# A change to a kernel

A Trainium2 kernel in raw Bass for eight cores. Each change is traced through the code before it is run; then its result is given, and at the end why.

## The inputs

From the reference program:

~~~python
D_MODEL = 1024
BATCH = 8
SEQ = 4096
DEPTH = 2
HEAD_DIM = 64
ATTN_GROUPS = ((128, 1), (512, 4), (2048, 16))
HEADS_PER_GROUP = 4
N_ATTN_HEADS = HEADS_PER_GROUP * len(ATTN_GROUPS)
ATTN_WIDTH = N_ATTN_HEADS * HEAD_DIM
ATTN_OUT_WIDTH = HEADS_PER_GROUP * HEAD_DIM
ROT_DIM = HEAD_DIM // 4
ROPE_THETA = 500000.0
POOL_WINDOWS = (2, 4, 8, 16)
POOL_WIDTH = D_MODEL // 2
POOL_GROUP = POOL_WIDTH // len(POOL_WINDOWS)
N_BRANCH = 2
IN_WIDTH = 3 * ATTN_WIDTH + POOL_WIDTH + N_BRANCH * D_MODEL
D_FF = (8 * D_MODEL // 3 + 127) // 128 * 128
CONV_WIDTH = 3
PLE_DIM = 256
DN_ALPHA = (2.0 * DEPTH) ** 0.25
DN_BETA = (8.0 * DEPTH) ** -0.25
LN_EPS = 1e-5
NEG_INF = -1e30
def setup_inputs(seed: int = 0) -> dict:
    key = jax.random.key(seed)
    ks = iter(jax.random.split(key, 32))
    def nrm(shape, scale):
        return jax.random.normal(next(ks), shape, jnp.float32) * scale
    return {
        "x": nrm((BATCH, SEQ, D_MODEL), 1.0),
        "p": nrm((DEPTH, BATCH, SEQ, PLE_DIM), 1.0),
        "ln0_g": 1.0 + nrm((D_MODEL,), 0.02),
        "ln0_b": nrm((D_MODEL,), 0.02),
        "w_in": nrm((DEPTH, D_MODEL, IN_WIDTH), D_MODEL ** -0.5),
        "w_attn_out": nrm((DEPTH, ATTN_OUT_WIDTH, D_MODEL), ATTN_OUT_WIDTH ** -0.5),
        "w_pool": nrm((DEPTH, len(POOL_WINDOWS), POOL_GROUP, POOL_GROUP), POOL_GROUP ** -0.5),
        "pool_scale": 1.0 + nrm((DEPTH, POOL_WIDTH), 0.02),
        "w_pool_out": nrm((DEPTH, POOL_WIDTH, D_MODEL), POOL_WIDTH ** -0.5),
        "w_o": nrm((DEPTH, D_MODEL, D_MODEL), DN_BETA * D_MODEL ** -0.5),
        "ln1_g": 1.0 + nrm((DEPTH, D_MODEL), 0.02),
        "ln1_b": nrm((DEPTH, D_MODEL), 0.02),
        "w_up": nrm((DEPTH, D_MODEL, 2 * D_FF), D_MODEL ** -0.5),
        "conv_w": nrm((DEPTH, CONV_WIDTH, 2 * D_FF), CONV_WIDTH ** -0.5),
        "conv_b": nrm((DEPTH, 2 * D_FF), 0.02),
        "w_down": nrm((DEPTH, D_FF, D_MODEL), DN_BETA * D_FF ** -0.5),
        "w_ple": nrm((DEPTH, PLE_DIM, D_MODEL), PLE_DIM ** -0.5),
        "w_ple_gate": nrm((DEPTH, D_MODEL, D_MODEL), D_MODEL ** -0.5),
        "ln2_g": 1.0 + nrm((DEPTH, D_MODEL), 0.02),
        "ln2_b": nrm((DEPTH, D_MODEL), 0.02),
    }
~~~

## The kernel

This version passes the check below. Parts that the changes do not touch are left out, as marked.

~~~python
import itertools
import math
from contextlib import ExitStack
import numpy as np
import concourse.bass as bass
import concourse.mybir as mybir
from concourse.bass_utils import run_bass_kernel_spmd
F32 = mybir.dt.float32
BF16 = mybir.dt.bfloat16
AF = mybir.ActivationFunctionType
ALU = mybir.AluOpType
S = 4096
D = 1024
KC = 8
TB = 512
NB = S // TB
L = 2
IN_W = 4864
DFF = 2816
NFF = 22
# ... lines 21 to 26 left out
QKV_W = 2304
# ... lines 28 to 34 left out
class Sched:
    NDMA = 24
    def __init__(self, nc, es):
# ... lines 38 to 40 left out
        self.cnt = {e: 0 for e in COMPUTE}
        self.sem = {e: es.enter_context(nc.semaphore("c_" + e)) for e in COMPUTE}
# ... lines 43 to 52 left out
    def place(self, key, owner, lo, hi):
        self.reg[key] = (owner, lo, hi)
        self.alias = {}
# ... lines 56 to 64 left out
    def _deps(self, eng, reads, writes):
# ... lines 66 to 83 left out
        for (sem, val, src) in toks:
# ... lines 85 to 87 left out
            if self.waited[eng].get(key, 0) >= val:
# ... lines 89 to 91 left out
        for key, (sem, val) in need.items():
            self.waited[eng][key] = val
# ... lines 94 to 102 left out
    def op(self, eng, fn, reads=(), writes=()):
        waits = self._deps(eng, reads, writes)
        self.cnt[eng] += 1
        tok = (self.sem[eng], self.cnt[eng], eng)
        self.ops[eng].append((waits, fn(_Rec()), self.sem[eng], 1))
        self._record(tok, reads, writes)
    def dma(self, q, out, in_, reads=(), writes=()):
        i = self.ndma[q]
        self.ndma[q] += 1
        sem = self.dsem[q][i % self.nd[q]]
        prev = 16 * (i // self.nd[q])
        val = prev + 16
        waits = self._deps(q, reads, writes)
        if prev > 0 and self.waited[q].get(id(sem), 0) < prev:
            waits.append((sem, prev))
            self.waited[q][id(sem)] = prev
        tok = (sem, val, "dma")
        self.ops[q].append((waits, ("dma_start", (), dict(out=out, in_=in_)), sem, 16))
        self._record(tok, reads, writes)
        return tok
    def final_wait(self, tokens):
        self.pending["sp"].extend(tokens)
        self.ops["sp"].append((self._deps("sp", (), ()), None, None, 0))
    def emit(self, block):
        def runner(e):
            def f(eng):
                for (waits, fn, sem, inc) in self.ops[e]:
                    for (s_, v_) in waits:
                        eng.wait_ge(s_, v_)
                    if fn is not None:
                        getattr(eng, fn[0])(*fn[1], **fn[2]).then_inc(sem, inc)
# ... lines 134 to 144 left out
def _tiles(n, w):
# ... lines 146 to 155 left out
    else:
        for t in range(6):
            half, piece = divmod(t, 3)
            cnt = min(8, NFF - 8 * piece)
            out[t, :, 0:cnt] = w[1024 * piece:1024 * piece + 128 * cnt, 512 * half:512 * half + 512].reshape(cnt, 128, 512).transpose(1, 0, 2)
    return out.reshape(TILED[n], 128, KC * 512)
def build_program(n_layers=L):
    nc = bass.Bass("TRN2", target_bir_lowering=False)
    es = ExitStack()
    with es:
        def din(name, shape, dt=F32):
            return nc.dram_tensor(name, list(shape), dt, kind="ExternalInput").ap()
# ... lines 168 to 181 left out
        hA = nc.dram_tensor("hA", [D, S], F32, kind="Internal").ap()
        hB = nc.dram_tensor("hB", [D, S], F32, kind="Internal").ap()
        pgd = nc.dram_tensor("pgd", [512, S], BF16, kind="Internal").ap()
        mask_bd = nc.dram_tensor("mask_bd", [128, 2176], BF16, kind="Internal").ap()
        hAb = nc.dram_tensor("hAb", [D, S], BF16, kind="Internal").ap()
# ... lines 187 to 193 stand in the diff
            return ap.rearrange("(k p) t -> p k t", p=128)
        sc = Sched(nc, es)
        BASE = 16512
        def at(name, off, shape, dt, key=None, dims=()):
            t = nc.alloc_sbuf_tensor_at(name, list(shape), dt, offset=BASE + off)
            size = (2 if dt == BF16 else 4) * math.prod(shape[1:])
            if key is not None:
                part = size // math.prod(dims)
                for n, ix in enumerate(itertools.product(*[range(d) for d in dims])):
                    sc.place(key(*ix), name, off + n * part, off + (n + 1) * part)
            return t
# ... lines 205 to 207 left out
        lnv = sb("lnv_s", [128, 2 + 4 * L, KC])
# ... lines 209 to 215 left out
        early_casts = []
        late_casts = []
        def wf_view(n, l_):
            k, c = next((k, c) for (n_, k, c) in WEIGHTS if n_ == n)
            return wf[n].rearrange("r e -> (r e)").rearrange("(l k c) -> l k c", l=L, k=k)[l_]
        def cast_pieces(n, l_, c0, c1):
            k, c = next((k, c) for (n_, k, c) in WEIGHTS if n_ == n)
            step = max(128, (262144 // (c1 - c0)) // 128 * 128)
# ... lines 224 to 232 left out
        def plan(lst, n, l_, c0, c1):
            ps = list(cast_pieces(n, l_, c0, c1))
            wspans.append((n, l_, c0, c1, [p_[2] for p_ in ps]))
            lst.extend(ps)
# ... lines 237 to 240 left out
        def tkeys(n, l_, t):
            ks_ = [("wb", n, l_, t, c0) for c0 in range(0, tlen(n, t), 2048)]
            assert all(q in sc.lastw for q in ks_), (n, l_, t)
            return ks_
        def plan_tiles(lst, n, l_):
            for t in range(TILED[n]):
# ... lines 247 to 252 stand in the diff
        plan_tiles(early_casts, "w_up", 0)
        plan(early_casts, "w_ple", 0, 0, 1024)
        plan_tiles(early_casts, "w_ple_gate", 0)
        plan_tiles(early_casts, "w_down", 0)
        for c0_ in (0, 384, 768, 1152, 1536, 1920, 2304, 2816, 3840, 4352):
            plan(late_casts, "w_in", 1, c0_, {1920: 2304, 2304: 2816, 2816: 3840, 3840: 4352, 4352: 4864}.get(c0_, c0_ + 384))
        for n_, c_ in (("w_attn_out", 1024), ("w_pool_out", 1024), ("w_pool", 128), ("w_o", 1024)):
# ... lines 260 to 266 left out
        def issue_cast(lst, n, after, keep=0):
            for _ in range(n):
                if len(lst) > keep:
                    a_ = lst.pop(0)
                    sc.dma("pool", a_[0], a_[1], reads=after, writes=[a_[2]])
# ... lines 272 to 276 left out
        class LN:
# ... lines 278 to 287 left out
            def acc(self, r, rk, kc, n):
                sq, acs, acq, K, eng = self.sq, self.acs, self.acq, self.key, self.add_eng
# ... lines 290 to 322 left out
            def affine(self, r, rk, kc, n, gi, bi, yb=None, ykey=None):
                kk = (rk, kc)
                if yb is not None:
                    sc.op("act", lambda e: e.activation(out=yb[:, kc, 0:n], in_=r[:, kc, 0:n], func=AF.Identity,
                                                        bias=lnv[:, bi, kc:kc + 1], scale=lnv[:, gi, kc:kc + 1]), reads=[kk, "lnv"], writes=[(ykey, kc)])
                sc.op("act", lambda e: e.activation(out=r[:, kc, 0:n], in_=r[:, kc, 0:n], func=AF.Identity,
                                                    bias=lnv[:, bi, kc:kc + 1], scale=lnv[:, gi, kc:kc + 1]), reads=[kk, "lnv"], writes=[kk])
        final_tokens = []
        gbank = [0]
        def next_bank():
# ... lines 333 to 335 left out
        def free(ap, dims):
            return bass.AP(tensor=ap.tensor, offset=ap.offset, ap=[ap.ap[0]] + list(dims))
        oT_all = at("oT_all", 2560, [128, 2, S], BF16, lambda pp, b: ("oT", pp, b), (2, NB))
        wga = at("wga", 18944, [128, KC, 1024], BF16)
        sc.place(("wga", 0), "wga", 18944, 35328)
        sc.place(("wga", 1), "wga", 18944, 35328)
        wao = at("wao", 35328, [128, 2, 1024], BF16, lambda: "wao")
# ... lines 343 to 376 stand in the diff
        hbE = [at("hbE%d" % s, o_, [128, KC, TE + 2], BF16, lambda s=s: ("hbE", s)) for s, o_ in enumerate((192000, 157184))]
        gT = at("gT", 2560, [128, NFF, TE], BF16, lambda i: ("gT", i), (NFF,))
        wple = at("wple", 165376, [128, 2, 1024], BF16, lambda: "wple")
# ... lines 380 to 389 left out
        hbA = [at("hbA%d" % s, o_, [128, KC, TB], BF16, lambda kc, s=s: ("hbA%d" % s, kc), (KC,)) for s, o_ in enumerate((73216, 65024))]
        cosb = at("cosb", 93696, [128, 2, TB], F32, lambda s: ("cosb", s), (2,))
        sinbs = [at("sinb%d" % i, o_, [128, 2, TB], F32, lambda s, i=i: ("sinb%d" % i, s), (2,)) for i, o_ in enumerate((207616, 157184))]
        m1 = at("m1", 48640, [128, 2, TB], F32, lambda j: ("m1", j), (2,))
        m2 = at("m2", 52736, [128, 2, TB], F32)
        for j_ in range(2):
            sc.place(("m2", j_), "m2", 52736 + 2048 * j_, 54784 + 2048 * j_)
# ... lines 397 to 403 stand in the diff
        sB = at("sB", 45248, [128, 536], F32, lambda: "sB")
        edg = at("edg", 47392, [128, 8], F32, lambda: "edg")
        r0 = [at("r0%d" % s, 143456 + 16384 * s, [128, KC, TB], F32, lambda kc, s=s: ("r0%d" % s, kc), (KC,)) for s in range(3)]
        ln0 = LN(192608, "0", TB, next_bank, ("dve", "dve"))
        def wq_at(c0):
            i = next(i for i, (a, b) in enumerate(wcols) if a <= c0 < b)
            return wq[i], c0 - wcols[i][0], ("wq", i)
        def load_wq(l, i):
            c0, c1 = wcols[i]
# ... lines 413 to 419 left out
        def load_cs(l, b):
            sl = b % 2
            bs = slice(b * TB, (b + 1) * TB)
            sc.dma("sp", cosb[:, sl], cosd[:, bs], writes=[("cosb", sl)])
            sc.dma("sp", sinbs[l][:, sl], sind[:, bs], writes=[("sinb%d" % l, sl)])
        carry = []
        for l in range(n_layers):
            g1, b1, g2, b2 = 2 + 4 * l, 3 + 4 * l, 4 + 4 * l, 5 + 4 * l
# ... lines 428 to 434 stand in the diff
                rd = [("xd", b) for b in blocks] + [("pd", b) for b in blocks]
                for hh in range(2):
                    for T, key, i0 in ((QT, "QT", 0), (KT, "KT", 4)):
                        ix = i0 + 2 * pp + hh
                        p0 = 64 * hh
                        for q, (lo_, num, srcd) in enumerate(((0, 8, xd[128 * g + 8 * ix:128 * g + 8 * ix + 8, lo:hi]),
# ... lines 441 to 473 stand in the diff
                for q in range(0, KC, 2):
                    sc.dma("sp", r0[s][:, q:q + 2], fm(xT)[:, q:q + 2, bs], writes=[("r0%d" % s, q), ("r0%d" % s, q + 1)])
            def ln0_steps(b):
                s3 = b % 3
# ... lines 478 to 483 stand in the diff
                    ln0.affine(r, rk, kc, TB, 0, 1, hbA[b % 2], hk)
                out = [lambda kc=kc: ln0.acc(r, rk, kc, TB) for kc in range(KC)]
                out = [lambda: None] + out + [lambda: None, lambda: None, lambda: ln0.mm(TB), lambda: ln0.root(TB)]
                out += [lambda kc=kc: chunk(kc) for kc in range(KC)]
# ... lines 488 to 537 left out
            def pool_end():
                b, rest = ends.pop(0)
                rest()
                lo = max(b * TB - 8, 0)
                hi = S if b == NB - 1 else b * TB + TB - 8
                o_ = lo - (b * TB - 8)
                sc.dma("sp", pgd.rearrange("(t p) s -> p t s", p=128)[:, :, lo:hi], pgst[:, :, o_:o_ + hi - lo],
                       reads=[(pgk, gi) for gi in range(4)], writes=[("pgd", b)])
            for b in range(NB):
                sl = b % 2
                hb = hbA[sl]
                hk = "hbA%d" % sl
                if l == 0 and 0 < b < NB - 2:
                    load_x(b + 2)
                if b + 1 < NB:
                    if l != 0:
                        load_hA(b + 1)
                    if l != 0 or b > 0:
                        load_cs(l, b + 1)
# ... lines 557 to 563 stand in the diff
                def feat(c0):
                    w_, o_, wk_ = wq_at(c0)
                    bk, bkey = next_bank()
                    for kc in range(KC):
# ... lines 568 to 575 stand in the diff
                for t in range(3):
                    bk, bkey = feat(128 * t)
                    j = t % 2
                    sc.op("dve", lambda e: e.tensor_tensor(out=m1[:, j, :], in0=bk[:], in1=cosb[:, sl], op=ALU.mult),
                          reads=[bkey, ("cosb", sl)], writes=[("m1", j)])
# ... lines 581 to 585 left out
                          reads=[("m1", j), ("m2", j), ("m2b", j)], writes=[("xst", sl)])
                    step()
                    if ends and t == 0:
                        pool_end()
# ... lines 590 to 596 stand in the diff
                    sc.op("act", lambda e: e.activation(out=pst[:, sl, t - 3, :], in_=bk[:], func=AF.Copy), reads=[bkey], writes=[("pst", sl)])
                    step()
                sc.dma("sp", pd.rearrange("(t p) s -> p t s", p=128)[:, :, bs], pst[:, sl], reads=[("pst", sl)], writes=[("pd", b)])
                rest = None
                for c in range(4):
                    if rest is not None:
                        rest()
                    bk, bkey = feat(QKV_W + 128 * c)
# ... lines 605 to 611 left out
                    step()
                    for h2 in range(2):
                        w_, o_, wk_ = wq_at(1536 + 384 * h2)
                        bk, bkey = next_bank()
# ... lines 616 to 634 stand in the diff
                bs = slice(b * TB, (b + 1) * TB)
                for q in halves:
                    sc.dma("sp", hf3[b % 3][:, q:q + 4], fm(hA)[:, q:q + 4, bs], reads=[("hA", b)], writes=[("hf%d" % (b % 3), kc) for kc in range(q, q + 4)])
            def load_pg(b):
                sc.dma("sp", pg[:], pgd.rearrange("(t p) s -> p t s", p=128)[:, :, b * TB:(b + 1) * TB],
                       reads=[("pgd", q) for q in range(b, min(b + 2, NB))], writes=[("pg", gi) for gi in range(4)])
            def load_wgb():
                for half in range(2):
                    cs_ = slice(512 * half, 512 * half + 512)
                    sc.dma("sp", wgb[:, :, cs_], wv[:, :, 3840 + 512 * half:4352 + 512 * half], reads=wkeys("w_in", l, 3840 + 512 * half, 4352 + 512 * half), writes=[("wgb", half)])
            def load_wo():
# ... lines 646 to 657 stand in the diff
                    bm, bmkey = next_bank()
                    sc.op("pe", lambda e: e.matmul(bm[:], wpl[:, gi, :], pg[:, gi, :], start=True, stop=True),
                          reads=["wpl", ("pg", gi)], writes=[bmkey])
                    sc.op("act", lambda e: e.activation(out=mixedT[:, gi, :], in_=bm[:], func=AF.Identity, scale=psc[:, l, gi:gi + 1]),
                          reads=[bmkey, "psc"], writes=[(mk, gi)])
            def out_proj(b, oc):
                r, rk = hf3[b % 3], "hf%d" % (b % 3)
                bk, bkey = next_bank()
                for kc in range(KC):
                    sc.op("pe", lambda e: e.matmul(bk[:], wo[:, kc, 128 * oc:128 * oc + 128], mT2[b % 2][:, kc, :], start=(kc == 0), stop=(kc == KC - 1)),
                          reads=[("wo", oc // 4), ("mT%d" % (b % 2), kc)], writes=[bkey])
                sc.op("dve", lambda e: e.scalar_tensor_tensor(out=r[:, oc, :], in0=r[:, oc, :], scalar=ALPHA, in1=bk[:], op0=ALU.mult, op1=ALU.add),
                      reads=[(rk, oc), bkey], writes=[(rk, oc)])
                lnD.acc(r, rk, oc, TB)
            def ln_chunk(b, kc):
                r, rk = hf3[b % 3], "hf%d" % (b % 3)
                lnD.norm(r, rk, kc, TB)
                k4 = kc % 4
                sc.op("act", lambda e: e.activation(out=ybD[:, kc, :], in_=r[:, kc, :], func=AF.Identity,
                                                    bias=lnv[:, b1, kc:kc + 1], scale=lnv[:, g1, kc:kc + 1]), reads=[(rk, kc), "lnv"], writes=[("ybD", kc)])
                sc.op("act", lambda e: e.activation(out=r[:, kc, :], in_=r[:, kc, :], func=AF.Identity,
                                                    bias=lnv[:, b1, kc:kc + 1], scale=lnv[:, g1, kc:kc + 1]), reads=[(rk, kc), "lnv"], writes=[(rk, kc)])
                if k4 == 3:
                    bs = slice(b * TB, (b + 1) * TB)
                    h4 = slice(kc - 3, kc + 1)
                    q_ = "act" if b == NB - 1 or (b == NB - 2 and kc == KC - 1) else "sp"
                    sc.dma(q_, fm(hBb)[:, h4, bs], ybD[:, h4], reads=[("ybD", q) for q in range(kc - 3, kc + 1)], writes=[("hBb", b, kc // 4)])
                    sc.dma(q_, fm(hB)[:, h4, bs], r[:, h4], reads=[(rk, q) for q in range(kc - 3, kc + 1)], writes=[("hB", b, kc // 4)])
            def seq(T, g, r, m0, n, ps_, u):
                d = DIL[g]
                return T[u][ps_, r + d * m0:r + d * (m0 + n - 1) + 1:d]
# ... lines 689 to 697 stand in the diff
                        else:
                            base = (0, 9 * r)[g]
                            lastc = 2 * nh
                            parts = []
                            for q, (q0, nq, col, oc_) in enumerate(((256 * h, 128, 0, 0), (256 * h, 256, 128, 0), (256 * h + 128, 128, 384, 128))):
# ... lines 703 to 705 left out
                            mk = 1 if h == 0 else (2 if h == nh - 1 else 0)
                        units.append((n, pp, g, r, h, parts, mk))
            def stage1(ui):
                (n, pp, g, r, h, parts, mk) = units[ui]
# ... lines 710 to 716 stand in the diff
                    sc.op("pe", lambda e: e.matmul(B8[q_], mask_b[:, 2048:2176], mask_b[:, 512 * mk:512 * mk + 512], start=True, stop=False),
                          reads=["mask_b"], writes=["bank%d" % q_])
                for i, (chunk, m0, q0, nq, col, oc_) in enumerate(parts):
                    for hh in range(2):
                        ps_ = slice(64 * hh, 64 * hh + 64)
                        q_ = 2 * s_ + hh
# ... lines 723 to 727 left out
            def stage2(ui):
                (n, pp, g, r, h, parts, mk) = units[ui]
                u = n % 2
                pr = ui % 4
                q_ = 6 + ui % 2
# ... lines 733 to 747 stand in the diff
            def finish_a(pp, j):
                ts = slice(1024 * j, 1024 * j + 1024)
                for hh in range(2):
                    sc.dma("sp", zd[2 * pp + hh:2 * pp + hh + 1, ts], acc[64 * (1 - hh):64 * (1 - hh) + 1, pp, hh, ts], reads=[("acc", pp)], writes=[("zd", pp, hh, j)])
                for hh in range(2):
                    sc.dma("sp", zt[:, j, hh, :], zd[2 * pp + hh, ts].rearrange("(p m) -> p m", p=128), reads=[("zd", pp, hh, j)], writes=[("zt", j, hh)])
            def finish_b(pp, j):
                ts = slice(1024 * j, 1024 * j + 1024)
                zk = [("zt", j, 0), ("zt", j, 1)]
                sc.op("dve", lambda e: e.reciprocal(out=zt[:, j], in_=zt[:, j]), reads=zk, writes=zk)
                for hh in range(2):
                    sc.dma("sp", rzd[2 * pp + hh, ts].rearrange("(p m) -> p m", p=128), zt[:, j, hh, :], reads=[zk[hh]], writes=[("rzd", pp, hh, j)])
# ... lines 760 to 776 stand in the diff
            todo = {}
# ... lines 778 to 796 stand in the diff
                if ui < len(units):
                    stage1(ui)
                if ui >= LAG:
                    stage2(ui - LAG)
                    n_ = units[ui - LAG][0]
# ... lines 802 to 807 stand in the diff
                    lay_load(*lays.pop(0))
            assert not todo
            load_wo()
# ... lines 811 to 814 left out
            def wload(wname, t, width=512):
                s_ = nring[0] % 6
                nring[0] += 1
                n_ = tlen(wname, t)
# ... lines 819 to 821 left out
            def spans(b):
                t0 = TE * b
                return t0, min(TE, S - t0)
            def load_block(b):
                sl = b % 2
                t0, n = spans(b)
                lo, hi = max(t0 - 1, 0), min(t0 + n + 1, S)
                off = lo - (t0 - 1)
                keys = [("hBb", q, w) for q in range(lo // TB, (hi - 1) // TB + 1) for w in range(2)]
                if b == 0:
                    sc.op("dve", lambda e: e.memset(hbE[sl][:, :, 0:1], 0.0), writes=[("hbE", sl)])
                if b == NE - 1:
                    sc.op("dve", lambda e: e.memset(hbE[sl][:, :, n + 1:n + 2], 0.0), writes=[("hbE", sl)])
                sc.dma("sp", hbE[sl][:, :, off:off + hi - lo], fm(hBb)[:, :, lo:hi], reads=keys, writes=[("hbE", sl)])
            def chunkE(b, kc, last=last, g2=g2, b2=b2):
                n = spans(b)[1]
                r, rk = rE[b % 2], "rE%d" % (b % 2)
# ... lines 839 to 843 left out
            def storeE(b, last=last):
                t0, n = spans(b)
                r, rk = rE[b % 2], "rE%d" % (b % 2)
# ... lines 847 to 853 left out
            for b in range(NB):
                bs = slice(b * TB, (b + 1) * TB)
                hk, mk_ = "hb%d" % (b % 2), "mT%d" % (b % 2)
                mT = mT2[b % 2]
                nxt, prv = b + 1 < NB, b > 0
                for oc in range(KC):
                    ocs = slice(128 * oc, 128 * oc + 128)
                    st_ = oc % 2
                    Y0, y0 = next_bank()
                    Y1, y1 = next_bank()
# ... lines 864 to 873 stand in the diff
                              reads=["wao", ("oT", k2, b)], writes=[y2])
                    for gi in range(4):
                        sc.op("pe", lambda e: e.matmul(Y3[:], wpo[:, gi, ocs], mixedT2[b % 2][:, gi, :], start=(gi == 0), stop=(gi == 3)),
                              reads=["wpo", ("mixedT%d" % (b % 2), gi)], writes=[y3])
# ... lines 878 to 898 left out
                    else:
                        if oc == 0:
                            finish_c(1, 2)
                        if oc == 1:
                            finish_b(1, 3)
# ... lines 904 to 921 stand in the diff
                            load_pg(b + 2)
                    if l == 0:
                        if oc in (1, 4, 6):
                            issue_cast(early_casts if early_casts else late_casts, 2, [], 0 if early_casts else n_late - n_late_mid)
# ... lines 926 to 939 left out
            for b in range(NE):
# ... lines 941 to 943 left out
                r, rk = rE[sl], "rE%d" % sl
# ... lines 945 to 1069 left out
    for gi in range(4):
# ... lines 1071 to 1095 left out
    lnv = np.zeros((128, 2 + 4 * L, KC), np.float32)
# ... lines 1097 to 1126 left out
~~~

## The check

Each version is built for the chip and then run in the instruction-level simulator with its race detector on. The run must end, and the outputs must be finite and agree with the reference within bounds. A version can fail by a data race, a semaphore race, a deadlock, NaN or inf, wrong values, a read of memory that it has not written, or a refusal by the build. The simulator fills memory that was never written with NaN and refuses most reads of bytes that still belong to an earlier tile.

## Change 1, to the kernel above

~~~diff
--- before.py
+++ after.py
@@ -187,7 +187,7 @@
         hBb = nc.dram_tensor("hBb", [D, S], BF16, kind="Internal").ap()
         xd = nc.dram_tensor("xd", [384, S], BF16, kind="Internal").ap()
         pd = nc.dram_tensor("pd", [1152, S], BF16, kind="Internal").ap()
-        vd = nc.dram_tensor("vd", [S, 6, 256], BF16, kind="Internal").ap()
+        vd = nc.dram_tensor("vd", [S, 3, 256], BF16, kind="Internal").ap()
         zd = nc.dram_tensor("zd", [4, S], F32, kind="Internal").ap()
         rzd = nc.dram_tensor("rzd", [4, S], F32, kind="Internal").ap()
         def fm(ap):
@@ -247,6 +247,9 @@
                 for c0 in range(0, tlen(n, t), 2048):
                     c1 = min(tlen(n, t), c0 + 2048)
                     lst.append((wt[n][l_, t, :, c0:c1], wtf[n][l_, t, :, c0:c1], ("wb", n, l_, t, c0)))
+        plan(early_casts, "w_in", 0, 2816, 3840)
+        for n_, c_ in (("w_attn_out", 1024), ("w_pool_out", 1024), ("w_pool", 128)):
+            plan(early_casts, n_, 0, 0, c_)
         plan(early_casts, "w_in", 0, 3840, 4352)
         plan(early_casts, "w_in", 0, 4352, 4864)
         plan(early_casts, "w_o", 0, 0, 1024)
@@ -343,34 +346,35 @@
         wpo = at("wpo", 39424, [128, 4, 1024], BF16, lambda: "wpo")
         wpl = at("wpl", 47616, [128, 4, 128], BF16, lambda: "wpl")
         acc = at("acc", 48640, [128, 2, 2, S], F32, lambda pp: ("acc", pp), (2,))
-        QT, KT, VT = [], [], []
-        for u, o_ in enumerate((148992, 114176)):
+        QT, KT = [], []
+        for u, o_ in enumerate((152576, 114176)):
             QT.append(at("QT%d" % u, o_, [128, S], BF16))
             KT.append(at("KT%d" % u, o_ + 8192, [128, S], BF16))
-            VT.append(at("VT%d" % u, o_ + 16384, [128, 36, 256], BF16, lambda c, u=u: ("VT", u, c), (36,)))
             for hh, q, part in itertools.product(range(2), range(3), range(2)):
                 sc.place(("QT", u, hh, q, part), "QT%d" % u, o_, o_ + 8192)
                 sc.place(("KT", u, hh, q, part), "KT%d" % u, o_ + 8192, o_ + 16384)
-        Pm = at("Pm", 183808, [128, 4, 2, 512], BF16, lambda j: ("Pm", j), (4,))
-        mask_b = at("mask_b", 192000, [128, 2176], BF16, lambda: "mask_b")
-        rz = at("rz", 196352, [128, 2, 1024], F32)
-        for j_, hh in itertools.product(range(2), range(2)):
-            sc.place(("rz", j_, hh), "rz", 196352 + 4096 * j_, 200448 + 4096 * j_)
-        zt = at("zt", 204544, [128, 4, 2, 8], F32, lambda j, hh: ("zt", j, hh), (4, 2))
+        VR = at("VR", 168960, [128, 36, 256], BF16, lambda c: ("VR", c), (36,))
+        VX = [at("VX%d" % u, o_, [128, 36, 192], BF16, lambda c, u=u: ("VX", u, c), (36,)) for u, o_ in enumerate((187392, 130560))]
+        Pm = at("Pm", 144384, [128, 4, 2, 512], BF16, lambda j: ("Pm", j), (4,))
+        mask_b = at("mask_b", 201216, [128, 2176], BF16, lambda: "mask_b")
+        rz = at("rz", 205568, [128, 1024], F32)
+        for hh in range(2):
+            sc.place(("rz", hh), "rz", 205568, 209664)
+        zt = at("zt", 209664, [128, 4, 2, 8], F32, lambda j, hh: ("zt", j, hh), (4, 2))
         hf3 = [at("hfD%d" % i, o_, [128, KC, TB], F32, lambda kc, i=i: ("hf%d" % i, kc), (KC,)) for i, o_ in enumerate((48640, 81408, 97792))]
-        wgb = at("wgb", 65024, [128, KC, 1024], BF16)
+        wgb = at("wgb", 168960, [128, KC, 1024], BF16)
         wo = at("wo", 114176, [128, KC, 1024], BF16)
         for half in range(2):
-            sc.place(("wgb", half), "wgb", 65024, 81408)
+            sc.place(("wgb", half), "wgb", 168960, 185344)
             sc.place(("wo", half), "wo", 114176, 130560)
-        hbD = at("hbD", 148992, [128, 2, KC, TB], BF16, lambda s, kc: ("hb%d" % s, kc), (2, KC))
-        pg = at("pg", 165376, [128, 4, TB], BF16, lambda gi: ("pg", gi), (4,))
-        mixedT2 = [at("mixedT%d" % i, o_, [128, 4, TB], BF16, lambda gi, i=i: ("mixedT%d" % i, gi), (4,)) for i, o_ in enumerate((169472, 208384))]
-        ybD = at("ybD", 173568, [128, KC, TB], BF16, lambda q: ("ybD", q), (KC,))
-        sga = at("sga", 183808, [128, 2, TB], F32, lambda j: ("sga", j), (2,))
-        sgb = at("sgb", 187904, [128, 2, TB], F32, lambda j: ("sgb", j), (2,))
-        mT2 = [at("mT%d" % i, o_, [128, KC, TB], BF16, lambda kc, i=i: ("mT%d" % i, kc), (KC,)) for i, o_ in enumerate((192000, 200192))]
-        lnD = LN(130560, "D", TB, next_bank, ("pool", "pool"))
+        hbD2 = [at("hbD%d" % i, o_, [128, KC, TB], BF16, lambda kc, i=i: ("hb%d" % i, kc), (KC,)) for i, o_ in enumerate((152576, 200192))]
+        pg = at("pg", 160768, [128, 4, TB], BF16, lambda gi: ("pg", gi), (4,))
+        mixedT2 = [at("mixedT%d" % i, o_, [128, 4, TB], BF16, lambda gi, i=i: ("mixedT%d" % i, gi), (4,)) for i, o_ in enumerate((164864, 208384))]
+        ybD = at("ybD", 138752, [128, KC, TB], BF16, lambda q: ("ybD", q), (KC,))
+        sga = at("sga", 185344, [128, 2, TB], F32, lambda j: ("sga", j), (2,))
+        sgb = at("sgb", 77312, [128, 2, TB], F32, lambda j: ("sgb", j), (2,))
+        mT2 = [at("mT%d" % i, o_, [128, KC, TB], BF16, lambda kc, i=i: ("mT%d" % i, kc), (KC,)) for i, o_ in enumerate((192000, 130560))]
+        lnD = LN(65024, "D", TB, next_bank, ("pool", "pool"))
         wr = [at("wr%d" % s, o_, [128, KC, 512], BF16, lambda s=s: ("wr", s)) for s, o_ in enumerate((97792, 105984, 148992, 22624, 30816, 39008))]
         yv = at("yv", 73216, [128, 3, TE], F32, lambda j: ("yv", j), (3,))
         yg = at("yg", 65024, [128, 3, TE], F32, lambda j: ("yg", j), (3,))
@@ -397,7 +401,7 @@
             sc.place(("m2b", j_), "m2", 52736 + 2048 * j_, 54784 + 2048 * j_)
         xst = at("xst", 56832, [128, 2, 3, TB], BF16, lambda s: ("xst", s), (2,))
         pst = at("pst", 2560, [128, 2, 9, TB], BF16, lambda s: ("pst", s), (2,))
-        vst = at("vst", 110080, [128, 4, 6, 256], BF16, lambda c: ("vst", c), (4,))
+        vst = at("vst", 110080, [128, 4, 768], BF16, lambda c: ("vst", c), (4,))
         cext = at("cext", 122368, [128, 4, 536], F32, lambda gi: ("cext", gi), (4,))
         pgsts = [at("pgst%d" % i, o_, [128, 4, 520], BF16, lambda gi, i=i: ("pgst%d" % i, gi), (4,)) for i, o_ in enumerate((130944, 207616))]
         sA = at("sA", 43104, [128, 536], F32, lambda: "sA")
@@ -428,7 +432,7 @@
             last = (l == n_layers - 1)
             sinb = sinbs[l]
             pgst, pgk = pgsts[l], "pgst%d" % l
-            groups = [(0, 0), (0, 1), (0, 2), (1, 2), (1, 1), (1, 0)]
+            groups = [(0, 1), (1, 1), (0, 2), (1, 2), (0, 0), (1, 0)]
             def load_qk(n, lo, hi, blocks, parts_):
                 pp, g = groups[n]
                 u = n % 2
@@ -441,33 +445,43 @@
                                                               (8, 8, xd[128 * g + 64 + 8 * ix:128 * g + 72 + 8 * ix, lo:hi]),
                                                               (16, 48, pd[384 * g + 48 * ix:384 * g + 48 * ix + 48, lo:hi]))):
                             sc.dma("sp", T[u][p0 + lo_:p0 + lo_ + num, lo:hi], srcd, reads=rd, writes=[(key, u, hh, q, w) for w in parts_])
-            def load_v(n, which):
-                pp, g = groups[n]
-                u = n % 2
-                col = 2 * g + pp
+            def load_v(g, which="all"):
                 rd = [("vd", b, w) for b in range(NB) for w in range(2)]
                 def vload(chunk, cnt, tok0, step, d, rd):
-                    srcv = vd[tok0:tok0 + 1, col, :]
-                    srcv = bass.AP(tensor=srcv.tensor, offset=srcv.offset, ap=[(1536 * d, 128), (1536 * step, cnt), (1, 256)])
-                    sc.dma("sp", VT[u][:, chunk:chunk + cnt, :], srcv, reads=rd, writes=[("VT", u, chunk + c) for c in range(cnt)])
+                    srcv = vd[tok0:tok0 + 1, g, :]
+                    srcv = bass.AP(tensor=srcv.tensor, offset=srcv.offset, ap=[(768 * d, 128), (768 * step, cnt), (1, 256)])
+                    sc.dma("sp", VR[:, chunk:chunk + cnt, :], srcv, reads=rd, writes=[("VR", chunk + c) for c in range(cnt)])
                 if g == 0:
-                    if which != "late":
-                        vload(0, 1, 0, 0, 1, rd[:2])
-                        vload(1, 27, 64, 128, 1, rd[:14])
-                    if which != "early":
-                        vload(28, 4, 64 + 27 * 128, 128, 1, rd[12:])
-                        vload(32, 1, S - 128, 0, 1, rd[14:])
+                    vload(0, 1, 0, 0, 1, rd)
+                    vload(1, 31, 64, 128, 1, rd)
+                    vload(32, 1, S - 128, 0, 1, rd)
                 elif g == 1:
                     for r in range(4):
-                        vload(9 * r, 1, r, 0, 4, rd)
-                        vload(9 * r + 1, 7, 4 * 64 + r, 512, 4, rd)
-                        vload(9 * r + 8, 1, 4 * 896 + r, 0, 4, rd)
+                        if which != "late":
+                            vload(9 * r, 1, r, 0, 4, rd[:14])
+                            vload(9 * r + 1, 6, 4 * 64 + r, 512, 4, rd[:14])
+                        if which != "early":
+                            vload(9 * r + 7, 1, 4 * 832 + r, 0, 4, rd[12:])
+                            vload(9 * r + 8, 1, 4 * 896 + r, 0, 4, rd[14:])
                 else:
                     for r in range(16):
                         vload(2 * r, 2, r, 2048, 16, rd)
+            def vones(u):
+                sc.op("pool", lambda e: e.memset(free(VX[u][:, 0, 64:128], [(192, 36), (1, 64)]), 1.0), writes=[("VX", u, c) for c in range(36)])
+            def expand(n, which="all"):
+                pp, g = groups[n]
+                u = n % 2
+                spans_ = {0: [(0, 11), (11, 11), (22, 11)], 1: [(9 * r, 9) for r in range(4)], 2: [(8 * r, 8) for r in range(4)]}[g]
+                if which == "early":
+                    spans_ = [(9 * r, 7) for r in range(4)]
+                elif which == "late":
+                    spans_ = [(9 * r + 7, 2) for r in range(4)]
+                for a_, cnt in spans_:
+                    sc.op("pool", lambda e: e.tensor_copy(out=free(VX[u][:, a_, 0:64], [(192, cnt), (128, 2), (1, 64)]),
+                                                          in_=free(VR[:, a_, 128 * pp:128 * pp + 64], [(256, cnt), (64, 2), (1, 64)])),
+                          reads=[("VR", a_ + c) for c in range(cnt)], writes=[("VX", u, a_ + c) for c in range(cnt)])
             def load_qkv(n):
                 load_qk(n, 0, S, range(NB), (0, 1))
-                load_v(n, "all")
             def load_x(b):
                 s = b % 3
                 bs = slice(b * TB, (b + 1) * TB)
@@ -478,6 +492,7 @@
                 r, rk, hk = r0[s3], "r0%d" % s3, "hbA%d" % (b % 2)
                 bs = slice(b * TB, (b + 1) * TB)
                 def fin():
+                    sc.dma("sp", fm(hAb)[:, :, bs], hbA[b % 2][:], reads=[(hk, kc) for kc in range(KC)], writes=[("hAb", b)])
                     sc.dma("sp", fm(hA)[:, :, bs], r[:], reads=[(rk, kc) for kc in range(KC)], writes=[("hA", b)])
                 def chunk(kc):
                     ln0.norm(r, rk, kc, TB)
@@ -557,7 +572,7 @@
                     if l == 0:
                         pend = ln0_steps(b + 1)
                 if l == 0:
-                    issue_cast(early_casts, 1 if b < 2 else 2, [(hk, 0)])
+                    issue_cast(early_casts, 2, [(hk, 0)])
                 else:
                     issue_cast(late_casts, 2, [(hk, 0)])
                 bs = slice(b * TB, (b + 1) * TB)
@@ -568,8 +583,6 @@
                         sc.op("pe", lambda e: e.matmul(bk[:], w_[:, kc, o_:o_ + 128], hb[:, kc, :], start=(kc == 0), stop=(kc == KC - 1)),
                               reads=[wk_, (hk, kc)], writes=[bkey])
                     return bk, bkey
-                if b == 0:
-                    sc.op("pool", lambda e: e.memset(free(vst[:, 0, 0, 64:128], [(1536, 4), (256, 6), (128, 2), (1, 64)]), 1.0), writes=[("vst", c) for c in range(4)])
                 def step():
                     if pend:
                         pend.pop(0)()
@@ -590,7 +603,9 @@
                 sc.dma("sp", xd.rearrange("(t p) s -> p t s", p=128)[:, :, bs], xst[:, sl], reads=[("xst", sl)], writes=[("xd", b)])
                 if b + 1 == NB:
                     load_qk(0, 0, 3584, range(7), (0,))
-                    load_v(0, "early")
+                    load_v(1, "early")
+                    vones(0)
+                    expand(0, "early")
                     sc.dma("sp", mask_b[:], mask_bd, reads=[("wb", "mask")], writes=["mask_b"])
                 for t in range(3, 12):
                     bk, bkey = feat(128 * t)
@@ -616,19 +631,20 @@
                         for kc in range(KC):
                             sc.op("pe", lambda e: e.matmul(bk[:, 0:384], hb[:, kc, 128 * c:128 * c + 128], w_[:, kc, :], start=(kc == 0), stop=(kc == KC - 1)),
                                   reads=[wk_, (hk, kc)], writes=[bkey])
-                        vdst = free(vst[:, c, 3 * h2, 0:64], [(256, 3), (128, 2), (1, 64)])
-                        vsrc = bk[:, 0:384].rearrange("p (a b e) -> p a b e", a=3, b=2)
-                        sc.op("act", lambda e: e.activation(out=vdst, in_=vsrc, func=AF.Copy), reads=[bkey], writes=[("vst", c)])
+                        sc.op("act", lambda e: e.activation(out=vst[:, c, 384 * h2:384 * h2 + 384], in_=bk[:, 0:384], func=AF.Copy), reads=[bkey], writes=[("vst", c)])
                         step()
                     if c % 2:
                         sc.dma("sp", vd.rearrange("(c p) u n -> p c (u n)", p=128)[:, 4 * b + c - 1:4 * b + c + 1, :],
-                               vst[:, c - 1:c + 1].rearrange("p c u n -> p c (u n)"), reads=[("vst", c - 1), ("vst", c)], writes=[("vd", b, c // 2)])
+                               vst[:, c - 1:c + 1], reads=[("vst", c - 1), ("vst", c)], writes=[("vd", b, c // 2)])
                 ends.append((b, rest))
                 while pend:
                     pend.pop(0)()
             pool_end()
             load_qk(0, 3584, S, (7,), (1,))
-            load_v(0, "late")
+            load_v(1, "late")
+            expand(0, "late")
+            vones(1)
+            expand(1)
             wv = wb["w_in"][l].rearrange("(k p) n -> p k n", p=128)
             wov = wb["w_o"][l].rearrange("(k p) n -> p k n", p=128)
             def load_h(b, halves=(0, 4)):
@@ -646,12 +662,8 @@
                 for half in range(2):
                     cs_ = slice(512 * half, 512 * half + 512)
                     sc.dma("sp", wo[:, :, cs_], wov[:, :, cs_], reads=wkeys("w_o", l, 512 * half, 512 * half + 512), writes=[("wo", half)])
-            def cast(b, kc, eng):
-                o_, i_ = hbD[:, b % 2, kc, :], hf3[b % 3][:, kc, :]
-                if eng == "act":
-                    sc.op("act", lambda e: e.activation(out=o_, in_=i_, func=AF.Copy), reads=[("hf%d" % (b % 3), kc)], writes=[("hb%d" % (b % 2), kc)])
-                else:
-                    sc.op("pool", lambda e: e.tensor_copy(out=o_, in_=i_), reads=[("hf%d" % (b % 3), kc)], writes=[("hb%d" % (b % 2), kc)])
+            def load_hb(b):
+                sc.dma("sp", hbD2[b % 2][:], fm(hAb)[:, :, b * TB:(b + 1) * TB], reads=[("hAb", b)], writes=[("hb%d" % (b % 2), kc) for kc in range(KC)])
             def mix(b):
                 mixedT, mk = mixedT2[b % 2], "mixedT%d" % (b % 2)
                 for gi in range(4):
@@ -689,9 +701,9 @@
             units = []
             for n, (pp, g) in enumerate(groups):
                 nres = (1, 4, 16)[g]
-                for r in range(nres):
-                    nh = S // nres // 256
-                    for h in range(nh):
+                nh = S // nres // 256
+                for h, r in itertools.product(range(nh), range(nres)):
+                    if True:
                         if g == 2:
                             parts = [(2 * r, 0, 0, 256, 0, 0), (2 * r + 1, 128, 0, 256, 256, 0)]
                             mk = 3
@@ -710,7 +722,7 @@
                 u = n % 2
                 s_ = ui % 3
                 pr = ui % 4
-                ps2 = (0,) if n == 0 and 256 * h + 320 <= 3584 else (0, 1)
+                ps2 = (0,) if n == 0 and 4 * (256 * h + 320) <= 3584 else (0, 1)
                 qk = [(k_, u, hh, q, w) for k_ in ("QT", "KT") for hh in range(2) for q in range(3) for w in ps2]
                 for hh in range(2):
                     q_ = 2 * s_ + hh
@@ -733,15 +745,15 @@
                 ob, okey = B8[q_], "bank%d" % q_
                 for hh in range(2):
                     for i, (chunk, m0, q0, nq, col, oc_) in enumerate(sorted(parts, key=lambda w: -w[3])):
-                        sc.op("pe", lambda e: e.matmul(ob[:, 256 * hh + oc_:256 * hh + oc_ + nq], VT[u][:, chunk, 64 * hh:64 * hh + 128], Pm[:, pr, hh, col:col + nq],
+                        sc.op("pe", lambda e: e.matmul(ob[:, 256 * hh + oc_:256 * hh + oc_ + nq], VX[u][:, chunk, 64 * hh:64 * hh + 128], Pm[:, pr, hh, col:col + nq],
                                                        start=(i == 0), stop=(i == len(parts) - 1)),
-                              reads=[("Pm", pr), ("VT", u, chunk)], writes=[okey])
+                              reads=[("Pm", pr), ("VX", u, chunk)], writes=[okey])
                 src_ = ob[:].rearrange("p (a b) -> p a b", a=2)
                 d = DIL[g]
                 t0 = r + 256 * h * d
                 dst = acc[:, pp, :, t0:t0 + 255 * d + 1:d]
                 ak = ("acc", pp)
-                if n in (0, 3):
+                if n in (0, 1):
                     sc.op("act", lambda e: e.activation(out=dst, in_=src_, func=AF.Copy), reads=[okey], writes=[ak])
                 else:
                     sc.op("dve", lambda e: e.tensor_tensor(out=dst, in0=src_, in1=dst, op=ALU.add), reads=[okey, ak], writes=[ak])
@@ -760,17 +772,15 @@
                 for hh in range(2):
                     srcz = rzd[2 * pp + hh:2 * pp + hh + 1, ts]
                     srcz = bass.AP(tensor=srcz.tensor, offset=srcz.offset, ap=[(0, 64), (1, 1024)])
-                    sc.dma("sp", rz[64 * hh:64 * hh + 64, j % 2, :], srcz, reads=[("rzd", pp, hh, j)], writes=[("rz", j % 2, hh)])
+                    sc.dma("sp", rz[64 * hh:64 * hh + 64, :], srcz, reads=[("rzd", pp, hh, j)], writes=[("rz", hh)])
             def finish_c(pp, j):
                 ts = slice(1024 * j, 1024 * j + 1024)
                 for hh in range(2):
                     ps_ = slice(64 * hh, 64 * hh + 64)
-                    sc.op("dve", lambda e: e.tensor_tensor(out=oT_all[ps_, pp, ts], in0=acc[ps_, pp, hh, ts], in1=rz[ps_, j % 2, :], op=ALU.mult),
-                          reads=[("acc", pp), ("rz", j % 2, hh)], writes=[("oT", pp, 2 * j), ("oT", pp, 2 * j + 1)])
+                    sc.op("dve", lambda e: e.tensor_tensor(out=oT_all[ps_, pp, ts], in0=acc[ps_, pp, hh, ts], in1=rz[ps_, :], op=ALU.mult),
+                          reads=[("acc", pp), ("rz", hh)], writes=[("oT", pp, 2 * j), ("oT", pp, 2 * j + 1)])
             def lay_load(tile, keys, wname, c0, c1):
-                if l == 0:
-                    sc.dma("pool", tile, wf_view(wname, 0).rearrange("(k p) n -> p k n", p=128)[:, :, c0:c1], writes=keys)
-                else:
+                if True:
                     sc.dma("sp", tile, wb[wname][l].rearrange("(k p) n -> p k n", p=128)[:, :, c0:c1], reads=wkeys(wname, l, c0, c1), writes=keys)
             lays = [(wga[:, :, 0:512], [("wga", 0)], "w_in", 2816, 3328), (wga[:, :, 512:1024], [("wga", 1)], "w_in", 3328, 3840),
                     (wao[:], ["wao"], "w_attn_out", 0, 1024), (wpo[:], ["wpo"], "w_pool_out", 0, 1024), (wpl[:], ["wpl"], "w_pool", 0, 128)]
@@ -778,19 +788,17 @@
             def when(u_, f):
                 todo.setdefault(u_, []).append(f)
             for j in range(4):
-                when(50 + 3 * j, lambda j=j: finish_a(0, j))
-                when(55 + 3 * j, lambda j=j: finish_b(0, j))
-                when(60 + 3 * j, lambda j=j: finish_c(0, j))
+                when(69 + 4 * j, lambda j=j: finish_a(0, j))
+                when(73 + 4 * j, lambda j=j: finish_b(0, j))
+                when(77 + 4 * j, lambda j=j: finish_c(0, j))
                 when(85 + 4 * j, lambda j=j: finish_a(1, j))
             for j in range(3):
                 when(89 + 4 * j, lambda j=j: finish_b(1, j))
             when(92, lambda: finish_c(1, 0))
             when(96, lambda: finish_c(1, 1))
-            when(71, lambda: load_h(0))
+            when(81, lambda: load_hb(0))
             when(82, lambda: load_pg(0))
-            when(73, load_wgb)
-            for kc in range(KC):
-                when(82 + kc, lambda kc=kc: cast(0, kc, "act"))
+            when(76, load_wgb)
             LAG = 2
             load_qkv(1)
             for ui in range(len(units) + LAG):
@@ -802,6 +810,11 @@
                     if ui - LAG + 1 == len(units) or units[ui - LAG + 1][0] != n_:
                         if n_ + 2 < 6:
                             load_qkv(n_ + 2)
+                            expand(n_ + 2)
+                            if n_ == 1:
+                                load_v(0)
+                if ui == 5:
+                    load_v(2)
                 for f_ in todo.pop(ui, ()):
                     f_()
                 if ui % 8 == 4 and lays:
@@ -864,10 +877,10 @@
                     Y2, y2 = next_bank()
                     Y3, y3 = next_bank()
                     for kc in range(KC):
-                        sc.op("pe", lambda e: e.matmul(Y0[:], wga[:, kc, ocs], hbD[:, b % 2, kc, :], start=(kc == 0), stop=(kc == KC - 1)),
+                        sc.op("pe", lambda e: e.matmul(Y0[:], wga[:, kc, ocs], hbD2[b % 2][:, kc, :], start=(kc == 0), stop=(kc == KC - 1)),
                               reads=[("wga", oc // 4), (hk, kc)], writes=[y0])
                     for kc in range(KC):
-                        sc.op("pe", lambda e: e.matmul(Y1[:], wgb[:, kc, ocs], hbD[:, b % 2, kc, :], start=(kc == 0), stop=(kc == KC - 1)),
+                        sc.op("pe", lambda e: e.matmul(Y1[:], wgb[:, kc, ocs], hbD2[b % 2][:, kc, :], start=(kc == 0), stop=(kc == KC - 1)),
                               reads=[("wgb", oc // 4), (hk, kc)], writes=[y1])
                     for k2 in range(2):
                         sc.op("pe", lambda e: e.matmul(Y2[:], wao[:, k2, ocs], oT_all[:, k2, bs], start=(k2 == 0), stop=(k2 == 1)),
@@ -904,18 +917,10 @@
                         if oc == 2:
                             finish_c(1, 3)
                     if nxt:
-                        if oc == (0 if prv else 2):
-                            load_h(b + 1)
-                        if prv:
-                            if oc in (3, 4):
-                                for kc in range(2):
-                                    cast(b + 1, 2 * (oc - 3) + kc, "act")
-                            if 3 <= oc < 7:
-                                cast(b + 1, oc + 1, "pool")
-                        elif oc in (5, 6):
-                            for kc in range(2):
-                                cast(b + 1, 4 * (oc - 5) + kc, "act")
-                                cast(b + 1, 4 * (oc - 5) + 2 + kc, "pool")
+                        if oc == 0:
+                            load_hb(b + 1)
+                    if oc == 2:
+                        load_h(b)
                     if nxt and oc == 5:
                         mix(b + 1)
                         if b + 2 < NB:
~~~

### Trace

**Step 1. The hunks in order.**
- `vd` shrinks from 6 to 3 slots of 256 per token.
- Four weight ranges join the head of `early_casts`.
- SBUF map: `VT` becomes `VR` plus `VX0/1`. `QT0`, `KT0`, `Pm`, `mask_b`, `rz` (now single), `zt`, `wgb`, `hbD2`, `pg`, `mixedT0`, `ybD`, `sga`, `sgb`, `mT2[1]` and `lnD` move.
- `vst` loses its ones.
- `groups` is reordered; `load_v` is keyed by g; `vones` and `expand` are added.
- `fin` also stores `hAb`; casts go 2 per block.
- Early and late V loads are for group 1.
- `cast` is replaced by `load_hb`.
- Units run h-outer, and `ps2` scales by 4.
- `stage2` reads `VX`; copies into `acc` are for n 0 and 1.
- `rz` loses index `j % 2`.
- `lay_load` always uses `wb`.
- `when` times move; `expand`/`load_v` join the unit loop.
- Phase D: `load_hb(b + 1)` at oc 0, `load_h(b)` at oc 2.

**Step 2. V layout.** Does the column order survive? The old unit 3·h2+a held V columns 128·(2g+pp). The new `vst` holds 768 plain columns, so slot g with offset `128 * pp` is column 256g+128pp, which is equal. `expand` writes 64 values at 0 and 64 at 128 of each 192-wide chunk, and `vones` fills 64:128 in 36 chunks. `VX[...64*hh:64*hh+128]` gives [v0, ones] and [ones, v1], as before. The strides 768·d and 768·step match the new row. The operands are BF16 in SBUF on Pool, with 3 free dims at most; closed.

**Step 3. Early/late split for g=1.** Chunk 9r+6 starts at 256+2560+r and ends at 2816+3+508=3327, below 3584, so `rd[:14]` (blocks 0 to 6) covers it. Chunk 9r+7 starts at 3328+r and ends by 3839: blocks 6 and 7, `rd[12:]`. Chunk 9r+8 starts at 3584: `rd[14:]`. In `ps2`, h=2 gives 4·832=3328, part 0 only; h=3 gives 4352, both parts. This holds.

**Step 4. Does `VR` hold the right group at each `expand`?** expand(0) and expand(1) use g=1. `load_v(2)` at ui 5 follows both and waits on Pool's reads of the `VR` keys. At the end of n=0, expand(2) takes g=2; at the end of n=1, expand(3) takes g=2 and then `load_v(0)` is issued. At the ends of n=2 and 3, expand(4) and expand(5) take g=0. Each uses the buffer whose last `stage2` was just issued. Groups 0 and 1 are g=1 for pp 0 and 1, and residues 0..3 over h 0..3 cover all of `acc`, so the ACT copy initialises it.

**Step 5. Casts.** Does `wkeys` find all pieces? w_in 2816:3840 has step 256, so 4 pieces; w_attn_out 1; w_pool_out 2; w_pool 1; the two 512-wide ranges 2 each; w_o 4. The sum is 16, equal to 2·8 issued in phase A. Nothing is missing at `load_wgb`, `load_wo` or the lays.

**Step 6. Attention map in bytes.** acc 48640–114176, QT1/KT1 to 130560, VX1 to 144384, Pm to 152576, QT0/KT0 to 168960, VR to 187392, VX0 to 201216, mask_b to 205568, rz to 209664, zt to 209920. There are no overlaps. Phase D's top is mixedT1, 208384+4096=212480; with BASE that is 228992, under 229376. The size of `LN` is on left-out lines; `lnD` has 12288 bytes before `sgb`, and no verdict is taken from that.

**Step 7. The unit-loop schedule.** There are 96 units, and ui runs to 97. pp 0's last group is units 64..79; `finish_a(0, j)` at 69+4j follows stage2(67+4j). c(0,j) and b(0,j+1) share ui 77+4j, with c registered first. c(0,3) precedes b(1,0) at 89; c(1,0) at 92 precedes b(1,1) at 93; c(1,1) at 96 precedes b(1,2) at 97. Single `rz` is thus consumed before each refill here. `load_wgb` at 76 follows expand(5) at ui 65; `load_hb(0)` at 81 follows the last QT0 use at 79; `load_pg(0)` at 82 likewise.

**Step 8. The tail in phase D, b=0.** c(1,2), b(1,3) and c(1,3) remain:
- oc 0: `finish_c(1, 2)`; then, under `if nxt`, `if oc == 0: load_hb(b + 1)`, that is `load_hb(1)`.
- oc 1: `finish_b(1, 3)`, which issues `sc.dma("sp", rz[64 * hh:64 * hh + 64, :], srcz, ...)`.
- oc 2: `finish_c(1, 3)`.

Is hbD1 clear of `rz`? `hbD2[1]` is at 200192, 8192 bytes, to 208384. `rz` is 205568–209664. They share 205568–208384, 2816 bytes per partition. Each kc slab is 1024 bytes, and (205568−200192)/1024=5.25, so the last three quarters of kc 5 and all of kc 6 and 7 are shared.

The block-1 load is issued first, then `rz` is written over it. In the old map `rz` was 196352–204544, hbD ended at 165376, and only mT1 shared bytes with it.

**Step 9. Is block 1 reloaded?** `load_hb` has only two callers: ui 81 for block 0, and oc 0 of block b for b+1. At b=1, oc 0 loads block 2 into hbD0. Nothing rewrites ("hb1", 5..7) before the Y0 and Y1 matmuls at b=1 read `hbD2[b % 2][:, kc, :]`. Alias dependencies can order the writes, but cannot restore the bytes. Thus ordering is not the fault, content is.

**Step 10. What do the matmuls see?** The overlap holds 704 fp32 reciprocals per partition, read as 1408 bf16 values. The upper halves are ordinary numbers; the lower halves are mantissa bits, close to arbitrary. A bf16 exponent field of all ones occurs about once in 256, so a few per partition are inf or NaN, and every contraction over 128 partitions in those columns meets many. Y0 and Y1 become NaN, and the gates, out projection and layer norm carry it into hB for block 1, in layer 0 already.

**Step 11. The other moves in D.** mixedT1 (208384) also overlaps `rz` and `zt`, but `mix(1)` comes at oc 5, after `finish_c(1, 3)`. `load_h(0)` at oc 2 lands on acc pp 0, finished at ui 89. hAb in layer 0 is written by `fin`; layer 1's writer is on left-out lines.

**Step 12. Weighing.** One fault is certain on every schedule: `rz` for (1,3) overwrites the block-1 activations in hbD1. No race is needed. The forecast is NaN spreading from block 1 of layer 0. Less likely labels are finite wrong values, or a refusal of the read as another tensor's bytes.

Verdict before the run: it produces NaN or inf (chance of passing: 4 in 100).

### Result

The version read memory that it had not written, or went out of bounds.

~~~text
RuntimeError: Attempt to read data for sbuf tensor hbD1_66 (id: 34) accessed memory that's potentially conflicting with
  - rz_58 (line 198, 
~~~

## Trying a fix

Step 8 found this fault: the refused read is of `hbD1_66`, and `rz_58` is the tile written over it; the message is cut after "line 198,". `load_hb(1)` must be issued after `finish_c(1, 3)`. Delaying that load is smaller than remapping tiles; later blocks have no `rz` traffic.

~~~diff
--- before.py
+++ after.py
@@ -918,5 +918,5 @@
                             finish_c(1, 3)
                     if nxt:
-                        if oc == 0:
+                        if oc == (0 if prv else 2):
                             load_hb(b + 1)
                     if oc == 2:
~~~

At block 0 the load now follows `finish_c(1, 3)` in program order, so the placement dependencies make it wait for the last `rz` read, and nothing overwrites hbD1 before the matmuls of block 1. No space or count changes. The remaining risk is a hidden second fault, likely in layer 1's keys for `hAb` or the size of `LN`, both on left-out lines. Chance of passing: 84 in 100.

The patched version failed with a data race.

~~~text
RaceCondition: Single-core race (core 0)
READ(acsD_78) without proper synchronization with prior op WRITE(yv_86) which is Activation instruction #889, but this READ is only synchronized with Activation instructions through #887.
Prior Instruction I-27402 : ACT Activation out=[dt.float32@yv_86_set:[[1368, 128], [1, 456]]] in=[dt.float32@bank_set+3073:[[4096, 128], [1, 456]], dt.float32@cw_s_set+154:[[352, 128], [1, 1]], dt.float32@cw_s_set+66:[[352, 128], [1, 1]], 0] func=ActivationFunctionType.Identity  update:S[c_act]++1
Current Instruction I-5856 :  PE Matmult out=[dt.float32@bank_set+1024:[[4096, 128], [1, 512]]] in=[dt.float32@acsD_78_set:[[512, 128], [1, 512]], dt.float32@ones_f_set:[[128, 128], [1, 128]]] start_tensor_calc=True stop_tensor_calc=True tile_size=(128, 128) tile_position=(0, 0)  update:S[c_pe]++1
~~~

### A second try, on top of the first

The first fault is gone; another that it hid now shows. ACT #889 writes `yv` (128 by 456 floats) before PE reads `acsD`, and that read knows ACT only through #887. `yv` is 73216–78688. Change 1 moved `lnD` from 130560 to 65024, and 12288 bytes reach 77312, so they share bytes. Likely left-out lines let the last layer norm of phase D run into phase E's first tiles, so `lnD` and `ybD` must stay clear of these. A repair needs room that phase E leaves alone: the phase-D offsets of the passing version. `ybD` and `mT2[1]` then return too, which moves `wgb`, `sga`, `sgb`, `hbD2`, `pg` and `mixedT0`. Since `Pm` ends at 152576 and `acc` pp 0 is read until ui 89, `load_hb(0)` goes to 97 and `load_wgb` to 90.

~~~diff
--- before.py
+++ after.py
@@ -363,17 +363,17 @@
         zt = at("zt", 209664, [128, 4, 2, 8], F32, lambda j, hh: ("zt", j, hh), (4, 2))
         hf3 = [at("hfD%d" % i, o_, [128, KC, TB], F32, lambda kc, i=i: ("hf%d" % i, kc), (KC,)) for i, o_ in enumerate((48640, 81408, 97792))]
-        wgb = at("wgb", 168960, [128, KC, 1024], BF16)
+        wgb = at("wgb", 65024, [128, KC, 1024], BF16)
         wo = at("wo", 114176, [128, KC, 1024], BF16)
         for half in range(2):
-            sc.place(("wgb", half), "wgb", 168960, 185344)
+            sc.place(("wgb", half), "wgb", 65024, 81408)
             sc.place(("wo", half), "wo", 114176, 130560)
-        hbD2 = [at("hbD%d" % i, o_, [128, KC, TB], BF16, lambda kc, i=i: ("hb%d" % i, kc), (KC,)) for i, o_ in enumerate((152576, 200192))]
-        pg = at("pg", 160768, [128, 4, TB], BF16, lambda gi: ("pg", gi), (4,))
-        mixedT2 = [at("mixedT%d" % i, o_, [128, 4, TB], BF16, lambda gi, i=i: ("mixedT%d" % i, gi), (4,)) for i, o_ in enumerate((164864, 208384))]
-        ybD = at("ybD", 138752, [128, KC, TB], BF16, lambda q: ("ybD", q), (KC,))
-        sga = at("sga", 185344, [128, 2, TB], F32, lambda j: ("sga", j), (2,))
-        sgb = at("sgb", 77312, [128, 2, TB], F32, lambda j: ("sgb", j), (2,))
-        mT2 = [at("mT%d" % i, o_, [128, KC, TB], BF16, lambda kc, i=i: ("mT%d" % i, kc), (KC,)) for i, o_ in enumerate((192000, 130560))]
-        lnD = LN(65024, "D", TB, next_bank, ("pool", "pool"))
+        hbD2 = [at("hbD%d" % i, o_, [128, KC, TB], BF16, lambda kc, i=i: ("hb%d" % i, kc), (KC,)) for i, o_ in enumerate((148992, 157184))]
+        pg = at("pg", 165376, [128, 4, TB], BF16, lambda gi: ("pg", gi), (4,))
+        mixedT2 = [at("mixedT%d" % i, o_, [128, 4, TB], BF16, lambda gi, i=i: ("mixedT%d" % i, gi), (4,)) for i, o_ in enumerate((169472, 208384))]
+        ybD = at("ybD", 173568, [128, KC, TB], BF16, lambda q: ("ybD", q), (KC,))
+        sga = at("sga", 183808, [128, 2, TB], F32, lambda j: ("sga", j), (2,))
+        sgb = at("sgb", 187904, [128, 2, TB], F32, lambda j: ("sgb", j), (2,))
+        mT2 = [at("mT%d" % i, o_, [128, KC, TB], BF16, lambda kc, i=i: ("mT%d" % i, kc), (KC,)) for i, o_ in enumerate((192000, 200192))]
+        lnD = LN(130560, "D", TB, next_bank, ("pool", "pool"))
         wr = [at("wr%d" % s, o_, [128, KC, 512], BF16, lambda s=s: ("wr", s)) for s, o_ in enumerate((97792, 105984, 148992, 22624, 30816, 39008))]
         yv = at("yv", 73216, [128, 3, TE], F32, lambda j: ("yv", j), (3,))
@@ -797,7 +797,7 @@
             when(92, lambda: finish_c(1, 0))
             when(96, lambda: finish_c(1, 1))
-            when(81, lambda: load_hb(0))
+            when(97, lambda: load_hb(0))
             when(82, lambda: load_pg(0))
-            when(76, load_wgb)
+            when(90, load_wgb)
             LAG = 2
             load_qkv(1)
~~~

`lnD` and `ybD` again lie where the passing version ran them beside phase E, so `yv` no longer touches `acsD`. The new risk is against the attention map: `hbD0` meets `Pm`, whose last reader is issued at ui 97 before the load; `wgb` meets `acc` pp 0, consumed at 89; `mT1` and `mixedT1` meet `rz` only after `finish_c(1, 3)`. Left-out keys of `hAb` in layer 1 remain unproven; passing is likelier than not. Chance of passing: 82 in 100.

The patched version passed the check.

The pass confirms a cure; the patched version was not run on a chip. No hunk of the second try was tested alone. Moving `hbD2[1]` to 157184 already clears `rz`, so the first try's delay now adds order. The early `load_wgb` and `load_hb(0)` are given up.

"12288 bytes reach 77312" is the room before `sgb`; the size of `LN` is left out. "must stay clear" for `ybD` guesses at left-out lines. Phase E does not leave all the restored offsets alone: `wgb` shares bytes with `yg` and `yv`, and `pg` and `wple` both start at 165376.

## Why change 1 failed

For the first fault, the check refuses a read whose bytes hold another tensor's later write; waits over aliases order accesses but cannot restore contents. Before the change, `rz` shared no bytes with `hbD`, which ended at 165376.

By the code's order, a chip would feed reciprocals to Y0 and Y1 as activations, so it would be harmed too (not run).

For the second, engines run unsynchronised, as the Trainium skill's architecture page states, so an ACT write and a PE read of the same bytes need a wait between them. The race detector found none here. Before the change no wait was needed for this pair: `lnD` began at 130560, far above `yv`. Whether left-out lines emit the last layer norm beside phase E, and why the kernel's dependencies over aliases gave this pair no wait, is not shown.

The trace in hindsight. The first cause was right, but the outcome forecast, NaN, was not: the simulator refused the read first, which step 12 ranked as less likely. Steps 8 and 9 decided it. The trace missed the second fault: step 6 withheld a verdict on the size of `LN`, and step 11 did not compare the moved `lnD` with phase E's `yv`.

Step 8 is false in "only mT1 shared bytes with it": the old `mT2[0]`, 192000 to 200192, also shared 3840 bytes with the old `rz` at 196352.

Step 10 is false in "every contraction over 128 partitions in those columns meets many". The source of `rz` is read with `ap=[(0, 64), (1, 1024)]`, so 64 partitions hold the same value, and a shared slab holds only two different values per column. At one in 256, each slab puts inf or NaN into about 2 in 256 of its shared even columns, 64 partitions at a time. Most even columns meet none, and odd columns gain none. Its NaN claim was a guess and was not run.

The size of `LN` and layer 1's writer of `hAb` rested on left-out lines. The pass of the patched version clears both for its own map only.

To carry over. When a buffer is moved or its load brought forward, list every tensor sharing its bytes, those of the next phase included, and check that none is written between the load and the last read, and that a wait orders accesses from different engines. Dependencies over aliases can order such writes but do not keep the contents, and the check can refuse the read before any NaN arises.
